# A change to a kernel

A Trainium2 kernel in Tile. Each change is traced through the code before it is run; then its result is given, and at the end why.

## The inputs

From the reference program:

~~~python
D_MODEL = 1024
BATCH = 1
SEQ = 2048
DEPTH = 1
CTX_LEN = 256
GRID_W = 64
ATT_HEADS = 8
ATT_KV_HEADS = 2
ATT_GROUP = ATT_HEADS // ATT_KV_HEADS
ATT_HEAD_DIM = 64
ATT_WIDTH = ATT_HEADS * ATT_HEAD_DIM
ATT_KV_WIDTH = ATT_KV_HEADS * ATT_HEAD_DIM
AXIS_DIM = ATT_HEAD_DIM // 2
ROPE_THETA = 10000.0
Q_BLOCK = 128
HG_HEADS = 4
HG_HEAD_DIM = 128
HG_WIDTH = HG_HEADS * HG_HEAD_DIM
MIX_WIDTH = ATT_WIDTH + HG_WIDTH
CHUNK = 64
D_FF = ((8 * D_MODEL // 3 + 255) // 256) * 256
EPS = 1e-6
IN_SIZES = (ATT_WIDTH, ATT_KV_WIDTH, ATT_KV_WIDTH, HG_WIDTH, HG_WIDTH, HG_WIDTH, HG_WIDTH, HG_WIDTH)
IN_COLS = sum(IN_SIZES)
IN_SPLIT_IDX = tuple(int(v) for v in np.cumsum(IN_SIZES)[:-1])
kernel_name = "hymba_gqa_hgrn2_prefix_dit_block"
_drawn_inputs = setup_inputs
def setup_inputs(seed: int = 0) -> dict:
    key = jax.random.key(seed)
    ks = jax.random.split(key, 17)
    nrm = lambda k, shape, s: jax.random.normal(k, shape, jnp.float32) * s
    return {
        "x": nrm(ks[0], (BATCH, SEQ, D_MODEL), 1.0),
        "c": nrm(ks[1], (BATCH, D_MODEL), 1.0),
        "ctx": nrm(ks[2], (BATCH, CTX_LEN, D_MODEL), 1.0),
        "c_ctx": nrm(ks[3], (D_MODEL,), 1.0),
        "w_mod": nrm(ks[4], (DEPTH, D_MODEL, 6 * D_MODEL), 0.5 * D_MODEL ** -0.5),
        "b_mod": nrm(ks[5], (DEPTH, 6 * D_MODEL), 0.02),
        "g_norm1": 1.0 + nrm(ks[6], (DEPTH, D_MODEL), 0.02),
        "w_in": nrm(ks[7], (DEPTH, D_MODEL, IN_COLS), D_MODEL ** -0.5),
        "g_q": 1.0 + nrm(ks[8], (DEPTH, ATT_HEAD_DIM), 0.02),
        "g_k": 1.0 + nrm(ks[9], (DEPTH, ATT_HEAD_DIM), 0.02),
        "lb_raw": nrm(ks[10], (DEPTH + 1, 2, HG_WIDTH), 0.5),
        "g_hg": 1.0 + nrm(ks[11], (DEPTH, HG_HEAD_DIM), 0.02),
        "w_out": nrm(ks[12], (DEPTH, MIX_WIDTH, D_MODEL), MIX_WIDTH ** -0.5),
        "g_norm2": 1.0 + nrm(ks[13], (DEPTH, D_MODEL), 0.02),
        "w_gu": nrm(ks[14], (DEPTH, D_MODEL, 2 * D_FF), D_MODEL ** -0.5),
        "w_down": nrm(ks[15], (DEPTH, D_FF, D_MODEL), D_FF ** -0.5),
        "g_final": 1.0 + nrm(ks[16], (D_MODEL,), 0.02),
    }
def setup_inputs(seed=0):
    import zlib
    import numpy as np
    out = dict(_drawn_inputs(seed))
    spreads = {}
    factors = {'ctx': 8.0,
     'c_ctx': 7.014,
     'g_norm1': 8.0,
     'g_q': 8.0,
     'g_k': 8.0,
     'lb_raw': 8.0,
     'g_hg': 8.0,
     'g_norm2': 8.0,
     'g_final': 2.861}
    for name, (base, spread) in spreads.items():
        noise = np.random.default_rng([zlib.crc32(name.encode()), seed]).standard_normal(out[name].shape)
        drawn = base * np.exp(spread * noise) if base else spread * noise
        out[name] = __import__('jax').numpy.asarray(drawn.astype(out[name].dtype))
    for name, factor in factors.items():
        out[name] = (out[name] * factor).astype(out[name].dtype)
    return out
~~~

## The kernel

This version passes the check below. Parts that the changes do not touch are left out, as marked.

~~~python
from contextlib import ExitStack
import numpy as np
import concourse.bass as bass
import concourse.tile as tile
from concourse import mybir
from concourse._compat import with_exitstack
F32 = mybir.dt.float32
F32R = mybir.dt.float32r
I32 = mybir.dt.int32
AF = mybir.ActivationFunctionType
ALU = mybir.AluOpType
AX = mybir.AxisListType
P = 128
D = 1024
KT = D // P
T = 2048
NC_TOK = 256
NTOK = T + NC_TOK
DFF = 2816
NFF = DFF // P
EPS = 1e-6
NH = 4
NCH = T // P
QSCALE = 128 ** -0.5
ASCALE = 64 ** -0.5
ROT = 4
RATE = 0.75
ARATE = 0.95
C_Q, C_K, C_HQ, C_I, C_FF, C_FB, C_G = 0, 512, 768, 1280, 1792, 2304, 2816
def rows_bcast(ap, n=P):
    return bass.AP(tensor=ap.tensor, offset=ap.offset, ap=[[0, n], [1, ap.size()]])
def strided(base, offset, dims):
    return bass.AP(
        tensor=base.tensor,
        offset=base.offset + offset,
        ap=[list(base.ap[0])] + [list(d) for d in dims],
    )
@with_exitstack
def block_kernel(ctx: ExitStack, tc: tile.TileContext, a: dict, out: bass.AP, dbg=None):
    nc = tc.nc
    PSUM = bass.MemoryType.PSUM
    f32v = lambda t: t.bitcast(F32)
    def pool(stack, name, bufs=1, space=None, side=None):
        kw = dict(name=name, bufs=bufs, reuse_waits="tile", side=side)
        if space is not None:
            kw["space"] = space
        return stack.enter_context(tc.tile_pool(**kw))
    def dram(name, shape):
        return tc.dram_tile(list(shape), F32, name=name)
# ... lines 50 to 52 left out
    s_i = [dram(f"s_i{j}", [NTOK, 256]) for j in range(2)]
    s_g = [dram(f"s_g{j}", [T, 256]) for j in range(2)]
# ... lines 55 to 60 left out
    s_hg = [dram(f"s_hg{h}", [T, P]) for h in range(NH)]
    s_x1 = dram("s_x1", [T, D])
    cst = pool(ctx, "cst")
    ident = cst.tile([P, P], F32, name="ident")
    nc.sync.dma_start(ident, a["k_ident"])
    identr = cst.tile([P, P], F32R, name="identr")
    nc.vector.tensor_copy(identr, ident)
    mhalf = cst.tile([P, 8], F32, name="mhalf")
    nc.gpsimd.memset(mhalf, -0.5)
    modc = cst.tile([P, 6, KT], F32, name="modc")
    gcol = cst.tile([P, 2, KT], F32, name="gcol")
    lbc = cst.tile([P, 2, 8], F32, name="lbc")
    def rstd_from(sp, ss, n, width, name):
        ms = sp.tile([P, width], F32, tag="ms", name=f"ms_{name}")
        nc.vector.tensor_scalar(ms, ss, 1.0 / n, EPS, op0=ALU.mult, op1=ALU.add)
        rs = sp.tile([P, width], F32, tag="rs", name=f"rs_{name}")
        nc.gpsimd.tensor_tensor(rs, ms, mhalf[:, :width], op=ALU.pow)
        return rs
    ones = cst.tile([P, 1], F32, name="ones")
    nc.gpsimd.memset(ones, 1.0)
    sc = cst.tile([P, KT, 2], F32, name="sc")
    seg = lambda r, c0: modrow[r, c0 * D:(c0 + 1) * D].rearrange("(k p) -> k p", p=P)
    w_mod_r = a["w_mod"][0].rearrange("(p k) c -> p k c", k=KT)
    def mod_store(sp, pm, j, rows):
        bm = sp.tile([2, 256], F32, tag="bm", name=f"bm{j}", bufs=1)
        nc.sync.dma_start(bm[:rows], bass.AP(
            tensor=a["b_mod"].tensor, offset=a["b_mod"].offset + j * 256,
            ap=[[0, rows], [1, 256]]))
        nc.vector.tensor_tensor(bm[:rows], bm[:rows], pm, op=ALU.add)
        nc.sync.dma_start(modrow[:rows, j * 256:(j + 1) * 256], bm[:rows])
    def columns(sp, ps, name, srcs, dst):
        n = sum(v.shape[0] for v in srcs)
        rw = sp.tile([32, P], F32, tag="rw", name=f"rw_{name}", bufs=1)
        o = 0
        for v in srcs:
            nc.sync.dma_start(rw[o:o + v.shape[0]], v)
            o += v.shape[0]
        pt = ps.tile([P, 512], F32, tag="t", name=f"pt_{name}")
        nc.tensor.transpose(pt[:, :n], rw[:n], ident[:n, :n])
        nc.vector.tensor_copy(dst, pt[:, :n])
    with ExitStack() as st:
        wmp = pool(st, "wmp", 5)
        sm = pool(st, "sm0", 2)
        ps_m = pool(st, "ps_m", 2, PSUM)
        ps_t = pool(st, "ps_t0", 2, PSUM)
        cc = sm.tile([P, KT, 2], F32, name="cc", bufs=1)
# ... lines 107 to 109 left out
        for j in range(8):
            wm = wmp.tile([P, KT, 256], F32, tag="wm", name=f"wm{j}")
            nc.sync.dma_start(wm, w_mod_r[:, :, j * 256:(j + 1) * 256])
            pm = ps_m.tile([P, 512], F32, tag="mm", name=f"pm{j}")
# ... lines 114 to 116 left out
            mod_store(sm, pm[:2, :256], j, 2)
# ... lines 118 to 120 left out
        columns(sm, ps_t, "m1", [seg(0, 1), seg(0, 0), seg(1, 1), seg(1, 0)],
                modc[:, 0:4, :].rearrange("p a k -> p (a k)"))
# ... lines 123 to 125 left out
        lr = sm.tile([P, 2, 8], F32, name="lr", bufs=1)
        columns(sm, ps_t, "lb", [a["lb_raw"][l].rearrange("d (h p) -> (d h) p", p=P) for l in range(2)],
                lr.rearrange("p a k -> p (a k)"))
        lm = sm.tile([P, 8], F32, name="lm", bufs=1)
# ... lines 130 to 137 left out
    with ExitStack() as st:
        wst_p = pool(st, "wst", 1, side="right")
        xp = ExitStack()
        xpp = pool(xp, "xp", 4, side="right")
        hTp = pool(st, "hT")
        sizes = [256, 512, 512, 512, 512]
        hT = [
            [hTp.tile([P, KT, n], F32R, name=f"hT{w}{b}") for w in "hl"]
# ... lines 146 to 149 left out
        sm = pool(st, "sm", 4)
        ps_mm = pool(st, "ps_mm", 4, PSUM)
        ps_t = pool(st, "ps_t", 2, PSUM)
        with ExitStack() as p1:
            ps_j = pool(p1, "ps_j", 1, PSUM)
            off = 0
            for b, n in enumerate(sizes):
# ... lines 157 to 160 left out
                for j in range(n // P):
                    xt = xpp.tile([P, D], F32, tag="xt", name=f"xt{b}_{j}")
                    nc.sync.dma_start(xt, src[j * P:(j + 1) * P, :])
                    jk = ps_j.tile([P, D], F32, tag="jk", name=f"jk{b}_{j}")
                    ss = sm.tile([P, 1], F32, tag="ss", name=f"ss{b}_{j}")
# ... lines 166 to 170 left out
                for k in range(KT):
                    pt = ps_t.tile([P, 512], F32, tag="t", name=f"xT{b}_{k}")
                    for j, xt in enumerate(xs):
                        nc.tensor.transpose(pt[:, j * P:(j + 1) * P], xt[:, k * P:(k + 1) * P], ident)
                    hh = ev.tile([P, 512], F32, tag="ev", name=f"h{b}_{k}")
# ... lines 176 to 178 left out
                    nc.gpsimd.tensor_tensor(hT[b][1][:, k, :], hh[:, :n], f32v(hT[b][0][:, k, :]),
                                            op=ALU.subtract)
# ... lines 181 to 185 left out
        ghg = qp.tile([P, P], F32, name="ghg")
        nc.sync.dma_start(ghg, rows_bcast(a["g_hg"]))
        gqk = qp.tile([P, 2, 64], F32, name="gqk")
# ... lines 189 to 191 left out
        def mod_chunk(j):
            wm = wst_p.tile([P, KT, 256], F32, tag="wst", name=f"wm{j}")
            nc.sync.dma_start(wm, w_mod_r[:, :, j * 256:(j + 1) * 256])
            yield
            acc = sm.tile([P, 256], F32, tag="macc", name=f"macc{j}", bufs=1)
# ... lines 197 to 202 left out
            pm = ps_t.tile([P, 512], F32, tag="t", name=f"pm{j}")
# ... lines 204 to 206 left out
        def load_w(pieces):
            i = nchunk[0]
            nchunk[0] += 1
            ws = wst_p.tile([P, KT, 256], F32, tag="wst", name=f"ws{i}")
# ... lines 211 to 216 left out
            wh = wp.tile([P, KT, 256], F32R, tag="wh", name=f"wh{i}")
            wl = wp.tile([P, KT, 256], F32R, tag="wl", name=f"wl{i}")
# ... lines 219 to 221 left out
        def mm_cols(pm, w, b, c0):
            n = sizes[b]
            for k in range(KT):
                for i, (wi, hi) in enumerate(((0, 0), (0, 1), (1, 0))):
                    nc.tensor.matmul(pm[:, :n], w[wi][:, k, c0:c0 + P], hT[b][hi][:, k, :],
                                     start=(k == 0 and i == 0), stop=(k == KT - 1 and i == 2))
        def mm_rows(pm, w, b, j):
            for k in range(KT):
                for i, (wi, hi) in enumerate(((0, 0), (1, 0), (0, 1))):
                    nc.tensor.matmul(pm, hT[b][hi][:, k, j * P:(j + 1) * P], w[wi][:, k, :],
                                     start=(k == 0 and i == 0), stop=(k == KT - 1 and i == 2))
        def jobs_hq(c, w):
            for b in range(1, 5):
                for j in range(2):
                    pm = ps_mm.tile([P, 512], F32, tag="mm", name=f"hq{c}{b}{j}")
                    mm_cols(pm, w, b, j * P)
                    e = ev.tile([P, 512], F32, tag="ev", name=f"hqe{c}{b}{j}")
                    nc.scalar.activation(e, pm, AF.Silu)
                    nc.sync.dma_start(s_hq[c * 2 + j][:, (b - 1) * 512:b * 512], e)
                    yield
        def jobs_f(h, w):
            t0 = 0
            for b, n in enumerate(sizes):
                ft = evF.tile([P, 512, 2], F32, tag="ft", name=f"ft{h}{b}")
                for d in range(2):
                    pm = ps_mm.tile([P, 512], F32, tag="mm", name=f"f{h}{b}{d}")
                    mm_cols(pm, w, b, d * P)
                    e = ev.tile([P, 512], F32, tag="ev", name=f"fe{h}{b}{d}")
# ... lines 250 to 257 left out
        def tiles_of(ctx_too):
            t = 0
            for b, n in enumerate(sizes):
                for j in range(n // P):
                    if b or ctx_too:
                        yield b, j, t
                    t += 1
        def jobs_i(c, w):
            for b, j, t in tiles_of(True):
                pm = ps_mm.tile([P, 512], F32, tag="mm", name=f"i{c}_{t}")
                mm_rows(pm[:, :256], w, b, j)
                e = ev.tile([P, 512], F32, tag="ev", name=f"ie{c}_{t}")
                nc.scalar.activation(e[:, :256], pm[:, :256], AF.Copy)
                nc.sync.dma_start(s_i[c][t * P:(t + 1) * P, :], e[:, :256])
                yield
        def jobs_g(c, w):
            for b, j, t in tiles_of(False):
                pm = ps_mm.tile([P, 512], F32, tag="mm", name=f"g{c}_{t}")
                mm_rows(pm[:, :256], w, b, j)
                e = ev.tile([P, 512], F32, tag="ev", name=f"ge{c}_{t}")
                nc.scalar.activation(e[:, :256], pm[:, :256], AF.Silu)
                e3 = e[:, :256].rearrange("p (h v) -> p h v", v=P)
                nc.vector.tensor_tensor(e3, e3, ghg[:, None, :].to_broadcast([P, 2, P]), op=ALU.mult)
                nc.sync.dma_start(s_g[c][(t - 2) * P:(t - 1) * P, :], e[:, :256])
                yield
        def jobs_q(c, w):
            for b, j, t in tiles_of(False):
                pm = ps_mm.tile([P, 512], F32, tag="mm", name=f"q{c}_{t}")
                mm_rows(pm[:, :256], w, b, j)
                e = ev.tile([P, 512], F32, tag="ev", name=f"qe{c}_{t}")
                nc.scalar.activation(e[:, :256], pm[:, :256], AF.Copy)
                nc.sync.dma_start(s_qraw[c, (t - 2) * P:(t - 1) * P, :], e[:, :256])
                yield
        def jobs_kv(_, w):
            for b, j, t in tiles_of(True):
                pm = ps_mm.tile([P, 512], F32, tag="mm", name=f"kv_{t}")
                mm_rows(pm[:, :256], w, b, j)
                e = ev.tile([P, 512], F32, tag="ev", name=f"ke_{t}")
# ... lines 296 to 304 left out
        def qk_side(t, c):
# ... lines 306 to 310 left out
            e = qp.tile([P, 512], F32, tag="qe", name=f"e{name}", bufs=2)
# ... lines 312 to 314 left out
            if lt is not None:
                cs = sm.tile([P, 2, 64], F32, tag="cs", name=f"cs{name}", bufs=2)
# ... lines 317 to 320 left out
            ss = sm.tile([P, 4], F32, tag="ss4", name=f"ss{name}")
# ... lines 322 to 342 left out
            if isq:
                for pr in range(2):
                    sk = qp.tile([P, 2, 2, 2, 64], F32R, tag="sk", name=f"s{name}{pr}")
# ... lines 346 to 352 left out
                    pt = ps_q.tile([P, 512], F32R, tag="pq", name=f"p{name}{pr}")
# ... lines 354 to 356 left out
                    qo = ev.tile([P, 512], F32, tag="ev", name=f"o{name}{pr}")
# ... lines 358 to 360 left out
            else:
                sk = qp.tile([P, 2, 2, 2, 64], F32R, tag="sk", name=f"s{name}")
# ... lines 363 to 366 left out
                pt = ps_q.tile([P, 512], F32R, tag="pq", name=f"p{name}")
# ... lines 368 to 374 left out
        side = []
        active = []
        def pump(n):
            while side and len(active) < n:
                active.append(side.pop(0))
            for gen in list(active):
                if next(gen, 0) == 0:
                    active.remove(gen)
# ... lines 383 to 391 left out
        for i, (f, c, _) in enumerate(steps):
# ... lines 393 to 413 left out
    with ExitStack() as st:
        kvp = pool(st, "kvp", 1, side="right")
        qpl = pool(st, "qpl", 2, side="right")
        op = pool(st, "op", 2, side="right")
        sm = pool(st, "sma", 8, side="right")
        tp = pool(st, "tp", 2, side="right")
        pp = pool(st, "pp", 4, side="right")
        ps_s = pool(st, "ps_s", 2, PSUM)
        ps_t = pool(st, "ps_tt", 1, PSUM)
        ps_av = pool(st, "ps_av", 1, PSUM)
        ps_f = pool(st, "ps_f", 4, PSUM)
        NKT = NTOK // P
        hst = ExitStack()
        hc = pool(hst, "hc")
        hp = pool(hst, "hp", 1)
        kp = pool(hst, "kp", 5)
        up = pool(hst, "up", 1)
        smh = pool(hst, "smh", 4)
        mask = hc.tile([P, 7, P], I32, name="mask")
        for lv in range(7):
            mf = up.tile([P, P], F32, tag="kt", name=f"mf{lv}", bufs=2)
# ... lines 435 to 437 left out
        def rot():
            nrot[0] += 1
            return nc.vector if nrot[0] % ROT == 0 else nc.gpsimd
        def hg_unit(h, u, V, S, units):
# ... lines 442 to 444 left out
            F = up.tile([P, 512, 2], F32, tag="F", name=f"F{h}{u}", bufs=1)
            nc.sync.dma_start(F[:, :n, :].rearrange("p t d -> p (t d)"),
                              s_f[h][:, t0 * 2:(t0 + n) * 2])
            M = up.tile([P, 512], F32, tag="M", name=f"M{h}{u}_0", bufs=2)
            C = up.tile([P, 512], F32, tag="C", name=f"C{h}{u}_0", bufs=2)
# ... lines 450 to 454 left out
            A = Q = None
            if u:
                A = kp.tile([P, 512], F32, tag="A", name=f"A{h}{u}", bufs=4)
                Q = kp.tile([P, 2, 512], F32, tag="Q", name=f"Q{h}{u}", bufs=4)
                q = up.tile([P, 512], F32, tag="q", name=f"q{h}{u}", bufs=1)
                nc.sync.dma_start(q, s_hq[h][:, (u - 1) * 512:u * 512])
                kk = up.tile([P, 512], F32, tag="o", name=f"kk{h}{u}", bufs=1)
# ... lines 462 to 464 left out
                pa = ps_f.tile([P, 512], F32, tag="f", name=f"pd{h}{u}")
# ... lines 466 to 471 left out
            for lv in range(7):
                hs = 1 << lv
                nb = n // hs
                if u:
                    pa = ps_f.tile([P, 512], F32, tag="f", name=f"pa{h}{u}{lv}")
# ... lines 477 to 485 left out
                M2 = up.tile([P, 512], F32, tag="M", name=f"M{h}{u}_{lv + 1}", bufs=2)
                C2 = up.tile([P, 512], F32, tag="C", name=f"C{h}{u}_{lv + 1}", bufs=2)
# ... lines 488 to 506 left out
                T2 = up.tile([P, nb // 2, 2], F32, tag=f"T{lv}", name=f"T{h}{u}_{lv}",
                             bufs=6 if lv == 6 else 1)
# ... lines 509 to 513 left out
            for d in range(2):
                pk = ps_f.tile([P, 512], F32, tag="f", name=f"pk{h}{u}{d}")
# ... lines 516 to 518 left out
                kt = up.tile([P, 512], F32, tag="kt", name=f"kt{h}{u}{d}", bufs=2)
                nc.scalar.activation(kt[:, :n], pk[:, :n], AF.Copy)
                KTs.append(kt)
            ps = ps_f.tile([P, 512], F32, tag="f", name=f"psf{h}{u}")
# ... lines 523 to 533 left out
            ps = ps_f.tile([P, 512], F32, tag="f", name=f"psb{h}{u}")
# ... lines 535 to 537 left out
            dSb = kp.tile([P, 4, P], F32, tag="dS", name=f"dS{h}{u}")
# ... lines 539 to 541 left out
        def recurrence():
            for h in range(NH):
                V = hp.tile([P, NTOK // P, P], F32, tag="V", name=f"V{h}")
                nc.sync.dma_start(V, s_i[h // 2][:, (h % 2) * P:(h % 2 + 1) * P]
                                  .rearrange("(t p) v -> p t v", p=P))
                S = hp.tile([P, NTOK // P + 1, P], F32, tag="S", name=f"S{h}")
                units = {}
                for u in range(5):
                    yield from hg_unit(h, u, V, S, units)
                Sb = smh.tile([P, P], F32, tag="Sb", name=f"Sb{h}_c")
                _, _, Tt, dSb = units[0]
                nc.vector.scalar_tensor_tensor(Sb, dSb[:, 1, :], Tt[:, 0, 1:2], dSb[:, 0, :],
                                               op0=ALU.mult, op1=ALU.add)
                for u in range(4, 0, -1):
                    A, Q, Tt, dSb = units[u]
                    po = ps_f.tile([P, 512], F32, tag="f", name=f"po{h}{u}")
                    for c in range(3, -1, -1):
                        g = (u - 1) * 4 + c
                        cs = slice(c * P, (c + 1) * P)
                        nc.tensor.matmul(po[:, cs], A[:, cs], V[:, g + 2, :], start=True, stop=False)
                        nc.tensor.matmul(po[:, cs], Q[:, 1, cs], S[:, g + 2, :], start=False, stop=False)
                        nc.tensor.matmul(po[:, cs], Q[:, 0, cs], Sb, start=False, stop=True)
                        if g:
                            Sn = smh.tile([P, P], F32, tag="Sb", name=f"Sb{h}_{g}")
                            nc.vector.scalar_tensor_tensor(Sn, Sb, Tt[:, c, 1:2], dSb[:, c, :],
                                                           op0=ALU.mult, op1=ALU.add)
                            Sb = Sn
                    o = up.tile([P, 512], F32, tag="o", name=f"o{h}{u}", bufs=1)
                    o3 = o.rearrange("p (c v) -> p c v", v=P)
                    p3 = po.rearrange("p (c v) -> p c v", v=P)
                    nc.scalar.activation(o, po, AF.Square)
                    ss = smh.tile([P, 4], F32, tag="ss4", name=f"sso{h}{u}")
                    nc.vector.tensor_reduce(ss, o3, axis=AX.X, op=ALU.add)
                    rs = rstd_from(smh, ss, P / QSCALE ** 2, 4, f"o{h}{u}")
                    nc.vector.tensor_scalar(rs, rs, QSCALE, None, op0=ALU.mult)
                    gt = up.tile([P, 4, P], F32, tag="gt", name=f"gt{h}{u}", bufs=1)
                    nc.sync.dma_start(gt, s_g[h // 2][(u - 1) * 512:u * 512, (h % 2) * P:(h % 2 + 1) * P]
                                      .rearrange("(c p) v -> p c v", p=P))
                    nc.vector.tensor_tensor(o3, p3, rs[:, :, None].to_broadcast([P, 4, P]), op=ALU.mult)
                    nc.gpsimd.tensor_tensor(o3, o3, gt, op=ALU.mult)
                    nc.sync.dma_start(s_hg[h][(u - 1) * 512:u * 512].rearrange("(c p) v -> p c v", p=P), o3)
                    yield
        SEG = [(o, min(512, NTOK - o)) for o in range(0, NTOK, 512)]
        NSEG = len(SEG)
        def load_kv(g, b):
            K = kvp.tile([P, NTOK], F32R, tag="K", name=f"K{g}_{b}")
            V = kvp.tile([P, NKT, P], F32R, tag="V", name=f"V{g}_{b}")
            nc.sync.dma_start(f32v(K), s_k[g])
            nc.sync.dma_start(f32v(V), s_v[g].rearrange("(t p) v -> p t v", p=P))
            return K, V
        def att_scores(it):
            b, qt, g, pr, kv = it["key"]
            nm = f"{qt}_{g}_{pr}"
            qs = qpl.tile([P, 2, 2, P], F32R, tag="qs", name=f"qs{nm}")
            nc.sync.dma_start(f32v(qs.rearrange("p a h t -> p (a h t)")), s_q[g][qt, pr])
            ls = sm.tile([P, 2, NSEG], F32, tag="ls", name=f"ls{nm}", bufs=3)
            fac = sm.tile([P, 2, NSEG], F32, tag="fac", name=f"fac{nm}", bufs=3)
            it.update(ls=ls, fac=fac, pr=[])
            for hh in range(2):
                pt = pp.tile([P, NTOK], F32, tag="pr", name=f"pr{nm}{hh}")
                neg = sm.tile([P, NSEG], F32, tag="neg", name=f"neg{nm}{hh}", bufs=2)
                for i, (k0, n) in enumerate(SEG):
                    s = ps_s.tile([P, 512], F32, tag="s", name=f"s{nm}{hh}{i}")
# ... lines 605 to 607 left out
                    mx = sm.tile([P, 1], F32, tag="mx", name=f"mx{nm}{hh}{i}", bufs=2)
# ... lines 609 to 624 left out
        def att_values(it):
            b, qt, g, pr, kv = it["key"]
            nm = f"{qt}_{g}_{pr}"
            av = ps_av.tile([P, 256], F32, tag="av", name=f"av{nm}")
            late = []
            def product(k2, ph, pl):
                for i in range(2):
                    kt = 2 * k2 + i
                    cs = slice(i * 256, (i + 1) * 256)
                    nc.tensor.matmul(av, kv[1][:, kt, :], ph[:, cs], start=(kt == 0), stop=False)
                    nc.tensor.matmul(av, kv[1][:, kt, :], pl[:, cs], start=False, stop=(kt == NKT - 1))
            for k2 in range(NKT // 2):
                pt = ps_t.tile([P, 512], F32, tag="t", name=f"pt{nm}_{k2}")
# ... lines 638 to 641 left out
                ph = tp.tile([P, 512], F32R, tag="ph", name=f"ph{nm}_{k2}")
                pl = tp.tile([P, 512], F32R, tag="pl", name=f"pl{nm}_{k2}")
# ... lines 644 to 650 left out
            ot = op.tile([P, 256], F32, tag="ot", name=f"ot{nm}", bufs=1)
            nc.scalar.activation(ot, av, AF.Copy)
            po = ps_t.tile([P, 512], F32, tag="t", name=f"po{nm}")
            for hh in range(2):
                nc.tensor.transpose(po[:, hh * P:(hh + 1) * P], ot[:, hh * P:(hh + 1) * P], ident)
            li = sm.tile([P, 2], F32, tag="li", name=f"li{nm}", bufs=2)
# ... lines 657 to 659 left out
            oo = op.tile([P, 2, 64], F32, tag="oo", name=f"oo{nm}")
# ... lines 661 to 692 left out
        def att_step():
            return next(att, -1) is not None
        rec = recurrence()
        debt = 0.0
# ... lines 697 to 710 left out
        rowp = pool(st, "rowp", 2)
        yp = pool(st, "yp", 7)
        gst = pool(st, "gst", 2)
        gw = pool(st, "gw", 2)
        dstp = pool(st, "dst", 1)
        dw = pool(st, "dw", 2)
# ... lines 717 to 719 left out
        def row(ap, name):
            r = rowp.tile([P, D], F32, tag="row", name=name)
            nc.sync.dma_start(r, rows_bcast(ap))
            return r
        def split_rows(src, nm):
            ws = dstp.tile([P, D], F32, tag="ds", name=f"ds{nm}")
            nc.sync.dma_start(ws, src)
            dh = dw.tile([P, D], F32R, tag="dh", name=f"dh{nm}")
            dl = dw.tile([P, D], F32R, tag="dl", name=f"dl{nm}")
            nc.scalar.activation(dh, ws, AF.Copy)
            nc.gpsimd.tensor_tensor(dl, ws, f32v(dh), op=ALU.subtract)
            return dh, dl
        def out_proj(b, h2):
            gate1 = row(modrow[0, 2 * D:3 * D], f"gate1_{b}")
            for s in range(2):
                mh = pp.tile([P, KT, 256], F32R, tag="pr", name=f"mh{b}{s}")
                ml = pp.tile([P, KT, 256], F32R, tag="pr", name=f"ml{b}{s}")
                toks = [b * 4 + s * 2 + j for j in range(2)]
                for j, t in enumerate(toks):
                    rw = slice(t * P, (t + 1) * P)
                    mx = yp.tile([P, D], F32, tag="y", name=f"mix{t}")
# ... lines 741 to 744 left out
                    for kk in range(2):
                        pt = ps_f.tile([P, 512], F32, tag="f", name=f"mt{t}_{kk}")
# ... lines 747 to 755 left out
                py = [[ps_f.tile([P, 512], F32, tag="f", name=f"y{t}_{hf}") for hf in range(2)]
                      for t in toks]
                for k in range(KT):
                    wh, wl = split_rows(a["w_out"][0, k * P:(k + 1) * P, :], f"o{b}{s}{k}")
# ... lines 760 to 769 left out
                for j, t in enumerate(toks):
                    rw = slice(t * P, (t + 1) * P)
                    xt = yp.tile([P, D], F32, tag="y", name=f"xr{t}")
                    nc.sync.dma_start(xt, a["x"][0, rw, :])
                    x1 = yp.tile([P, D], F32, tag="y", name=f"x1_{t}")
# ... lines 775 to 779 left out
                    ss = smf.tile([P, 1], F32, tag="ss", name=f"ss2_{t}")
# ... lines 781 to 785 left out
                for kk in range(KT // 2):
                    pt = ps_f.tile([P, 512], F32, tag="f", name=f"nt{b}{s}{kk}")
# ... lines 788 to 792 left out
                    hh = tmp.tile([P, 512], F32, tag="sa", name=f"h2{b}{s}{kk}")
# ... lines 794 to 804 left out
        GRP = 2
        def feed_forward(b, h2):
            ys = [yp.tile([P, D], F32, tag="y", name=f"yy{b}_{j}") for j in range(4)]
            grp = []
            for ff in range(NFF):
                nm = f"{b}_{ff}"
                gws = []
                for ab in range(2):
                    ws = gst.tile([P, KT, P], F32, tag="gs", name=f"gs{nm}{ab}")
                    c0 = ab * DFF + ff * P
                    nc.sync.dma_start(ws, a["w_gu"][0, :, c0:c0 + P].rearrange("(k p) c -> p k c", p=P))
                    wh = gw.tile([P, KT, P], F32R, tag="gh", name=f"gh{nm}{ab}")
                    wl = gw.tile([P, KT, P], F32R, tag="gl", name=f"gl{nm}{ab}")
# ... lines 818 to 821 left out
                hh = hid.tile([P, 512], F32R, tag="hh", name=f"hh{nm}")
                hl = hid.tile([P, 512], F32R, tag="hl", name=f"hl{nm}")
                pg = []
                for ab in range(2):
                    p = ps_f.tile([P, 512], F32, tag="f", name=f"pg{nm}{ab}")
# ... lines 827 to 832 left out
                t = tmp.tile([P, 512], F32, tag="sa", name=f"sa{nm}")
                nc.scalar.activation(t, pg[0], AF.Silu)
                nc.vector.tensor_tensor(t, pg[1], t, op=ALU.mult)
# ... lines 836 to 842 left out
                if last:
                    gate2 = row(modrow[0, 5 * D:6 * D], f"gate2_{b}")
                    gfin = row(a["g_final"], f"gfin_{b}")
                    for j in range(4):
                        t = b * 4 + j
                        x1 = yp.tile([P, D], F32, tag="y", name=f"xf{t}")
# ... lines 849 to 851 left out
                for j in range(4):
                    ts_ = slice(j * P, (j + 1) * P)
                    for hf in range(2):
                        cs = slice(hf * 512, (hf + 1) * 512)
                        pd = ps_f.tile([P, 512], F32, tag="f", name=f"pd{nm}{j}{hf}")
# ... lines 857 to 866 left out
                        else:
                            t = tmp.tile([P, 512], F32, tag="sa", name=f"g2{nm}{j}{hf}")
# ... lines 869 to 871 left out
                    if last:
                        t = b * 4 + j
                        rw = slice(t * P, (t + 1) * P)
                        jk = yp.tile([P, D], F32, tag="y", name=f"jk{t}")
                        ss = smf.tile([P, 1], F32, tag="ss", name=f"ssf{t}")
# ... lines 877 to 881 left out
        for b in range(4):
            h2 = [h2p.tile([P, KT, 512], F32R, tag=f"h2{w}", name=f"h2{w}{b}") for w in "hl"]
            busy = b < 3
            debt = 0.0
            for stage in (out_proj(b, h2), feed_forward(b, h2)):
                for dt in stage:
                    debt += dt * ARATE
# ... lines 889 to 893 left out
def _constants():
    inv = np.float32(10000.0) ** (-np.arange(0, 32, 2, dtype=np.float32) / np.float32(32))
    row = np.repeat(np.arange(T // 64, dtype=np.float32), 64)
    col = np.tile(np.arange(64, dtype=np.float32), T // 64)
# ... lines 898 to 907 left out
_INS = ["x", "c", "ctx", "c_ctx", "w_mod", "b_mod", "g_norm1", "w_in", "g_q", "g_k", "lb_raw",
        "g_hg", "w_out", "g_norm2", "w_gu", "w_down", "g_final"]
_OUTS = [((1, T, D), "float32")]
def kernel(**inputs):
# ... lines 912 to 917 left out
    for name, arr in given.items():
        arrays[f"in_{name}_dram"] = arr
        args[name] = nc.dram_tensor(f"in_{name}_dram", arr.shape, mybir.dt.from_np(arr.dtype),
                                    kind="ExternalInput").ap()
    outs = [nc.dram_tensor(f"out_{i}_dram", s, mybir.dt.from_np(np.dtype(d)), kind="ExternalOutput").ap()
            for i, (s, d) in enumerate(_OUTS)]
    with tile.TileContext(nc) as tc:
# ... lines 925 to 928 left out
~~~

## The check

Each version is built for the chip and then run in the instruction-level simulator with its race detector on. The run must end, and the outputs must be finite and agree with the reference within bounds. A version can fail by a data race, a semaphore race, a deadlock, NaN or inf, wrong values, a read of memory that it has not written, or a refusal by the build. The simulator fills memory that was never written with NaN and refuses most reads of bytes that still belong to an earlier tile. Tile gives a tile its slot at its first write; tiles of one tag take their slots in the order in which the code first writes them, while other ready work may be reordered; a deadlock over slots is found when the kernel is built.

## Change 1, to the kernel above

~~~diff
--- before.py
+++ after.py
@@ -25,7 +25,8 @@
 ASCALE = 64 ** -0.5
 ROT = 4
 RATE = 0.75
-ARATE = 0.95
+ARATE = 0.8
+PRATE = 1.6
 C_Q, C_K, C_HQ, C_I, C_FF, C_FB, C_G = 0, 512, 768, 1280, 1792, 2304, 2816
 def rows_bcast(ap, n=P):
     return bass.AP(tensor=ap.tensor, offset=ap.offset, ap=[[0, n], [1, ap.size()]])
@@ -412,12 +413,13 @@
         nc.vector.scalar_tensor_tensor(modc[:, 4, :], modc[:, 4, :], 1.0, gcol[:, 1, :],
                                        op0=ALU.add, op1=ALU.mult)
     with ExitStack() as st:
-        kvp = pool(st, "kvp", 1, side="right")
-        qpl = pool(st, "qpl", 2, side="right")
-        op = pool(st, "op", 2, side="right")
-        sm = pool(st, "sma", 8, side="right")
-        tp = pool(st, "tp", 2, side="right")
         pp = pool(st, "pp", 4, side="right")
+        att_st = ExitStack()
+        kvp = pool(att_st, "kvp", 1, side="right")
+        qpl = pool(att_st, "qpl", 2, side="right")
+        op = pool(att_st, "op", 2, side="right")
+        sm = pool(att_st, "sma", 8, side="right")
+        tp = pool(att_st, "tp", 2, side="right")
         ps_s = pool(st, "ps_s", 2, PSUM)
         ps_t = pool(st, "ps_tt", 1, PSUM)
         ps_av = pool(st, "ps_av", 1, PSUM)
@@ -425,8 +427,8 @@
         NKT = NTOK // P
         hst = ExitStack()
         hc = pool(hst, "hc")
-        hp = pool(hst, "hp", 1)
-        kp = pool(hst, "kp", 5)
+        hp = pool(hst, "hp", 2)
+        kp = pool(hst, "kp", 7)
         up = pool(hst, "up", 1)
         smh = pool(hst, "smh", 4)
         mask = hc.tile([P, 7, P], I32, name="mask")
@@ -442,11 +444,11 @@
             n = 256 if u == 0 else 512
             nch = n // P
             t0 = 0 if u == 0 else 256 + (u - 1) * 512
-            F = up.tile([P, 512, 2], F32, tag="F", name=f"F{h}{u}", bufs=1)
+            F = up.tile([P, 512, 2], F32, tag="F", name=f"F{h}{u}", bufs=2)
             nc.sync.dma_start(F[:, :n, :].rearrange("p t d -> p (t d)"),
                               s_f[h][:, t0 * 2:(t0 + n) * 2])
-            M = up.tile([P, 512], F32, tag="M", name=f"M{h}{u}_0", bufs=2)
-            C = up.tile([P, 512], F32, tag="C", name=f"C{h}{u}_0", bufs=2)
+            M = up.tile([P, 512], F32, tag="M", name=f"M{h}{u}_0", bufs=4)
+            C = up.tile([P, 512], F32, tag="C", name=f"C{h}{u}_0", bufs=4)
             pair = "p (j s) -> p j s"
             nc.scalar.activation(M[:, :n].rearrange(pair, s=2), strided(F[:], 0, [[4, n // 2], [3, 2]]),
                                  AF.Identity, scale=-1.0, bias=1.0)
@@ -454,9 +456,9 @@
                                  AF.Identity, scale=-1.0, bias=1.0)
             A = Q = None
             if u:
-                A = kp.tile([P, 512], F32, tag="A", name=f"A{h}{u}", bufs=4)
-                Q = kp.tile([P, 2, 512], F32, tag="Q", name=f"Q{h}{u}", bufs=4)
-                q = up.tile([P, 512], F32, tag="q", name=f"q{h}{u}", bufs=1)
+                A = kp.tile([P, 512], F32, tag="A", name=f"A{h}{u}", bufs=5)
+                Q = kp.tile([P, 2, 512], F32, tag="Q", name=f"Q{h}{u}", bufs=5)
+                q = up.tile([P, 512], F32, tag="q", name=f"q{h}{u}", bufs=2)
                 nc.sync.dma_start(q, s_hq[h][:, (u - 1) * 512:u * 512])
                 kk = up.tile([P, 512], F32, tag="o", name=f"kk{h}{u}", bufs=1)
                 nc.gpsimd.tensor_tensor(kk, M, C, op=ALU.add)
@@ -483,8 +485,8 @@
                         A.rearrange("p (c t) -> p c t", t=P),
                         mask[:, lv, None, :].to_broadcast([P, 4, P]),
                         pa.rearrange("p (c t) -> p c t", t=P))
-                M2 = up.tile([P, 512], F32, tag="M", name=f"M{h}{u}_{lv + 1}", bufs=2)
-                C2 = up.tile([P, 512], F32, tag="C", name=f"C{h}{u}_{lv + 1}", bufs=2)
+                M2 = up.tile([P, 512], F32, tag="M", name=f"M{h}{u}_{lv + 1}", bufs=4)
+                C2 = up.tile([P, 512], F32, tag="C", name=f"C{h}{u}_{lv + 1}", bufs=4)
                 if nb >= 4:
                     g4 = nb // 4
                     odim = [[4 * hs, g4], [3 * hs, 2], [1, hs]]
@@ -505,7 +507,7 @@
                     rot().tensor_tensor(Q4[:, 0, :, 0, :], Q4[:, 0, :, 0, :],
                                         T3[:, :, 1, 1][:, :, None].to_broadcast(sh), op=ALU.mult)
                 T2 = up.tile([P, nb // 2, 2], F32, tag=f"T{lv}", name=f"T{h}{u}_{lv}",
-                             bufs=6 if lv == 6 else 1)
+                             bufs=8 if lv == 6 else 2)
                 T3 = Tt[:, :nb, :].rearrange("p (j s) d -> p j s d", s=2)
                 nc.vector.tensor_tensor(T2, T3[:, :, 0, :], T3[:, :, 1, :], op=ALU.mult)
                 M, C, Tt = M2, C2, T2
@@ -516,7 +518,7 @@
                 for c in range(nch):
                     src = (M, C)[(c + d) % 2]
                     nc.tensor.transpose(pk[:, c * P:(c + 1) * P], src[:, c * P:(c + 1) * P], ident)
-                kt = up.tile([P, 512], F32, tag="kt", name=f"kt{h}{u}{d}", bufs=2)
+                kt = up.tile([P, 512], F32, tag="kt", name=f"kt{h}{u}{d}", bufs=3)
                 nc.scalar.activation(kt[:, :n], pk[:, :n], AF.Copy)
                 KTs.append(kt)
             ps = ps_f.tile([P, 512], F32, tag="f", name=f"psf{h}{u}")
@@ -539,48 +541,75 @@
             nc.scalar.activation(dSb[:, :nch, :].rearrange("p c v -> p (c v)"), ps[:, :n], AF.Copy)
             units[u] = A, Q, Tt, dSb
             yield
+        def head_out(h, V, S, units):
+            Sb = smh.tile([P, P], F32, tag="Sb", name=f"Sb{h}_c")
+            _, _, Tt, dSb = units[0]
+            nc.vector.scalar_tensor_tensor(Sb, dSb[:, 1, :], Tt[:, 0, 1:2], dSb[:, 0, :],
+                                           op0=ALU.mult, op1=ALU.add)
+            for u in range(4, 0, -1):
+                A, Q, Tt, dSb = units[u]
+                po = ps_f.tile([P, 512], F32, tag="f", name=f"po{h}{u}")
+                for c in range(3, -1, -1):
+                    g = (u - 1) * 4 + c
+                    cs = slice(c * P, (c + 1) * P)
+                    nc.tensor.matmul(po[:, cs], A[:, cs], V[:, g + 2, :], start=True, stop=False)
+                    nc.tensor.matmul(po[:, cs], Q[:, 1, cs], S[:, g + 2, :], start=False, stop=False)
+                    nc.tensor.matmul(po[:, cs], Q[:, 0, cs], Sb, start=False, stop=True)
+                    if g:
+                        Sn = smh.tile([P, P], F32, tag="Sb", name=f"Sb{h}_{g}")
+                        nc.vector.scalar_tensor_tensor(Sn, Sb, Tt[:, c, 1:2], dSb[:, c, :],
+                                                       op0=ALU.mult, op1=ALU.add)
+                        Sb = Sn
+                o = up.tile([P, 512], F32, tag="o", name=f"o{h}{u}")
+                o3 = o.rearrange("p (c v) -> p c v", v=P)
+                p3 = po.rearrange("p (c v) -> p c v", v=P)
+                nc.scalar.activation(o, po, AF.Square)
+                ss = smh.tile([P, 4], F32, tag="ss4", name=f"sso{h}{u}")
+                nc.vector.tensor_reduce(ss, o3, axis=AX.X, op=ALU.add)
+                rs = rstd_from(smh, ss, P / QSCALE ** 2, 4, f"o{h}{u}")
+                nc.vector.tensor_scalar(rs, rs, QSCALE, None, op0=ALU.mult)
+                gt = up.tile([P, 4, P], F32, tag="gt", name=f"gt{h}{u}", bufs=1)
+                nc.sync.dma_start(gt, s_g[h // 2][(u - 1) * 512:u * 512, (h % 2) * P:(h % 2 + 1) * P]
+                                  .rearrange("(c p) v -> p c v", p=P))
+                yield
+                nc.vector.tensor_tensor(o3, p3, rs[:, :, None].to_broadcast([P, 4, P]), op=ALU.mult)
+                nc.gpsimd.tensor_tensor(o3, o3, gt, op=ALU.mult)
+                nc.sync.dma_start(s_hg[h][(u - 1) * 512:u * 512].rearrange("(c p) v -> p c v", p=P), o3)
+                yield
         def recurrence():
-            for h in range(NH):
-                V = hp.tile([P, NTOK // P, P], F32, tag="V", name=f"V{h}")
-                nc.sync.dma_start(V, s_i[h // 2][:, (h % 2) * P:(h % 2 + 1) * P]
-                                  .rearrange("(t p) v -> p t v", p=P))
-                S = hp.tile([P, NTOK // P + 1, P], F32, tag="S", name=f"S{h}")
-                units = {}
-                for u in range(5):
-                    yield from hg_unit(h, u, V, S, units)
-                Sb = smh.tile([P, P], F32, tag="Sb", name=f"Sb{h}_c")
-                _, _, Tt, dSb = units[0]
-                nc.vector.scalar_tensor_tensor(Sb, dSb[:, 1, :], Tt[:, 0, 1:2], dSb[:, 0, :],
-                                               op0=ALU.mult, op1=ALU.add)
-                for u in range(4, 0, -1):
-                    A, Q, Tt, dSb = units[u]
-                    po = ps_f.tile([P, 512], F32, tag="f", name=f"po{h}{u}")
-                    for c in range(3, -1, -1):
-                        g = (u - 1) * 4 + c
-                        cs = slice(c * P, (c + 1) * P)
-                        nc.tensor.matmul(po[:, cs], A[:, cs], V[:, g + 2, :], start=True, stop=False)
-                        nc.tensor.matmul(po[:, cs], Q[:, 1, cs], S[:, g + 2, :], start=False, stop=False)
-                        nc.tensor.matmul(po[:, cs], Q[:, 0, cs], Sb, start=False, stop=True)
-                        if g:
-                            Sn = smh.tile([P, P], F32, tag="Sb", name=f"Sb{h}_{g}")
-                            nc.vector.scalar_tensor_tensor(Sn, Sb, Tt[:, c, 1:2], dSb[:, c, :],
-                                                           op0=ALU.mult, op1=ALU.add)
-                            Sb = Sn
-                    o = up.tile([P, 512], F32, tag="o", name=f"o{h}{u}", bufs=1)
-                    o3 = o.rearrange("p (c v) -> p c v", v=P)
-                    p3 = po.rearrange("p (c v) -> p c v", v=P)
-                    nc.scalar.activation(o, po, AF.Square)
-                    ss = smh.tile([P, 4], F32, tag="ss4", name=f"sso{h}{u}")
-                    nc.vector.tensor_reduce(ss, o3, axis=AX.X, op=ALU.add)
-                    rs = rstd_from(smh, ss, P / QSCALE ** 2, 4, f"o{h}{u}")
-                    nc.vector.tensor_scalar(rs, rs, QSCALE, None, op0=ALU.mult)
-                    gt = up.tile([P, 4, P], F32, tag="gt", name=f"gt{h}{u}", bufs=1)
-                    nc.sync.dma_start(gt, s_g[h // 2][(u - 1) * 512:u * 512, (h % 2) * P:(h % 2 + 1) * P]
-                                      .rearrange("(c p) v -> p c v", p=P))
-                    nc.vector.tensor_tensor(o3, p3, rs[:, :, None].to_broadcast([P, 4, P]), op=ALU.mult)
-                    nc.gpsimd.tensor_tensor(o3, o3, gt, op=ALU.mult)
-                    nc.sync.dma_start(s_hg[h][(u - 1) * 512:u * 512].rearrange("(c p) v -> p c v", p=P), o3)
-                    yield
+            def stream():
+                for h in range(NH):
+                    V = hp.tile([P, NTOK // P, P], F32, tag="V", name=f"V{h}")
+                    nc.sync.dma_start(V, s_i[h // 2][:, (h % 2) * P:(h % 2 + 1) * P]
+                                      .rearrange("(t p) v -> p t v", p=P))
+                    S = hp.tile([P, NTOK // P + 1, P], F32, tag="S", name=f"S{h}")
+                    units = {}
+                    for u in range(5):
+                        yield hg_unit(h, u, V, S, units), None
+                    yield head_out(h, V, S, units), units
+            pending = stream()
+            live = []
+            more = True
+            while live or more:
+                while more and len(live) < 2:
+                    nxt = next(pending, None)
+                    if nxt is None:
+                        more = False
+                        break
+                    gen, units = nxt
+                    if units is not None:
+                        while len(units) < 5:
+                            for g in list(live):
+                                if next(g, 0) == 0:
+                                    live.remove(g)
+                                else:
+                                    yield
+                    live.append(gen)
+                for g in list(live):
+                    if next(g, 0) == 0:
+                        live.remove(g)
+                    else:
+                        yield
         SEG = [(o, min(512, NTOK - o)) for o in range(0, NTOK, 512)]
         NSEG = len(SEG)
         def load_kv(g, b):
@@ -721,13 +750,14 @@
             r = rowp.tile([P, D], F32, tag="row", name=name)
             nc.sync.dma_start(r, rows_bcast(ap))
             return r
-        def split_rows(src, nm):
-            ws = dstp.tile([P, D], F32, tag="ds", name=f"ds{nm}")
+        def split_rows(src, nm, alt=False):
+            sp, stg, wp, tg = (gst, "gs", gw, "g") if alt else (dstp, "ds", dw, "d")
+            ws = sp.tile([P, D], F32, tag=stg, name=f"ds{nm}")
             nc.sync.dma_start(ws, src)
-            dh = dw.tile([P, D], F32R, tag="dh", name=f"dh{nm}")
-            dl = dw.tile([P, D], F32R, tag="dl", name=f"dl{nm}")
+            dh = wp.tile([P, D], F32R, tag=f"{tg}h", name=f"dh{nm}")
+            dl = wp.tile([P, D], F32R, tag=f"{tg}l", name=f"dl{nm}")
             nc.scalar.activation(dh, ws, AF.Copy)
-            nc.gpsimd.tensor_tensor(dl, ws, f32v(dh), op=ALU.subtract)
+            (nc.vector if alt else nc.gpsimd).tensor_tensor(dl, ws, f32v(dh), op=ALU.subtract)
             return dh, dl
         def out_proj(b, h2):
             gate1 = row(modrow[0, 2 * D:3 * D], f"gate1_{b}")
@@ -756,7 +786,7 @@
                 py = [[ps_f.tile([P, 512], F32, tag="f", name=f"y{t}_{hf}") for hf in range(2)]
                       for t in toks]
                 for k in range(KT):
-                    wh, wl = split_rows(a["w_out"][0, k * P:(k + 1) * P, :], f"o{b}{s}{k}")
+                    wh, wl = split_rows(a["w_out"][0, k * P:(k + 1) * P, :], f"o{b}{s}{k}", alt=(k % 2 == 1))
                     for j in range(2):
                         ts_ = slice(j * P, (j + 1) * P)
                         for hf in range(2):
@@ -831,8 +861,9 @@
                     pg.append(p)
                     yield 5.2
                 t = tmp.tile([P, 512], F32, tag="sa", name=f"sa{nm}")
-                nc.scalar.activation(t, pg[0], AF.Silu)
-                nc.vector.tensor_tensor(t, pg[1], t, op=ALU.mult)
+                nc.scalar.activation(t, pg[0], AF.Tanh, scale=0.5)
+                nc.vector.scalar_tensor_tensor(t, t, 1.0, pg[0], op0=ALU.add, op1=ALU.mult)
+                nc.vector.scalar_tensor_tensor(t, t, 0.5, pg[1], op0=ALU.mult, op1=ALU.mult)
                 nc.scalar.activation(hh, t, AF.Copy)
                 nc.vector.tensor_tensor(hl, t, f32v(hh), op=ALU.subtract)
                 grp.append((hh, hl, dh, dl))
@@ -883,9 +914,13 @@
             h2 = [h2p.tile([P, KT, 512], F32R, tag=f"h2{w}", name=f"h2{w}{b}") for w in "hl"]
             busy = b < 3
             debt = 0.0
-            for stage in (out_proj(b, h2), feed_forward(b, h2)):
+            if b == 3:
+                att_st.close()
+                gw = pool(st, "gw3", 4, side="right")
+                gst = pool(st, "gst3", 4, side="right")
+            for stage, rate in ((out_proj(b, h2), PRATE), (feed_forward(b, h2), ARATE)):
                 for dt in stage:
-                    debt += dt * ARATE
+                    debt += dt * rate
                     while busy and debt >= 1:
                         debt -= 1
                         busy = not att_step()
~~~

### Trace

1. The diff, hunk by hunk.
- ARATE becomes 0.8 and PRATE 1.6 is new.
- `pp` opens first on the right side. `kvp`, `qpl`, `op`, `sma` and `tp` move to `att_st`.
- `hp` goes 1→2, `kp` 5→7.
- `F` 2, `M`/`C` 4, `A`/`Q` 5, `q` 2, `T0..T5` 2, `T6` 8, `kt` 3.
- The head's output part becomes `head_out`, with a yield between `gt` and the product. `recurrence` drives up to two generators.
- `split_rows` gains `alt`, which uses `gst`/`gw` and VectorE.
- Silu becomes Tanh plus two VectorE instructions.
- At `b == 3`, `att_st` closes and `gw3`, `gst3` open on the right.

2. Does closing `att_st` respect stack order? On the right side, `pp` lies below the five attention pools, and nothing printed opens above them on the right before the close. `gw3` and `gst3` then sit above `pp` and leave before it. `busy = b < 3`, so block 3 takes no attention step. The end of attention for b=2 lies in left-out lines 889-893. On printed lines the order holds.

3. Do the generators see the new pools? `gw` and `gst` are locals of `block_kernel`, rebound in the same scope. The generators made at b=3 run after the rebinding, so `split_rows` and `feed_forward` take them from `gw3`/`gst3`. Earlier tiles keep their own slots.

4. Space in the recurrence phase, bytes per partition.
- Right: `pp` 4×9216=36864, `kvp` 18432, `qpl` 4096, `op` 1024+1024=2048, `tp` 8192. Sum 69632, plus `sma` small tiles of about 0.6 KiB.
- Left: visible `cst` 1472, mask 3584, `hp` 2×(9216+9728)=37888, `kp` 10240+20480+14336=45056.
- `up`: F 8192, M 8192, C 8192, q 4096, o 2048, kt 6144, gt 2048, which is 38912. `T0..T6`: 4096+2048+1024+512+256+128+256=8320. `smh` 2048+384=2432.
- Left sum 137664. Total 207296 plus about 0.6 KiB, against about 208 KiB (224 KiB less 16 KiB, as the Trainium skill's SBUF page gives it). It fits on visible lines with about 5 KiB over.

5. Space at b=3.
- Right: 36864 + `gw3` 4×2×4096=32768 + `gst3` 16384 = 86016.
- Left: `rowp` 8192, `yp` 28672, `gst` 8192, `gw` 16384, `dst` 4096, `dw` 16384, sum 81920. `h2p` at least 32768. `hid` must hold two of `hh` and `hl` for `GRP = 2`, at least 8192. `tmp` at least 2048. `cst` 1472.
- Total at least 212416, which is about 400 below about 212,800. The depths of `hid`, `tmp` and `smf` are in left-out lines. A second `tmp` buffer would bring 214464, over the limit. The lines shown do not prove an overflow, so this stays the largest open risk. The lower bound fits.

6. Tag `kt`: `mf` still says `bufs=2`, while the transposed tile says `bufs=3`. Could the builder object, or keep two? With two slots the third write waits for the first tile's release, as in the old code. Whether a mixed depth is refused is unknown builder behaviour. It is left open, with little weight.

7. Recurrence driver, first trips. `live` becomes [unit(0,0), unit(0,1)] and both advance in turn. Each unit holds at most M_lv and M_{lv+1}, so two units hold 4 of 4. `C` is alike. `T_lv` lives until the next level, two units, 2 of 2. The printed context places level work before the `KTs` loop. The yields inside it are left out.

8. Does `head_out` start before its data exists? `while len(units) < 5` drives `live` until `units[4]` is stored, and `units[u]` is set before the final yield. Removal runs over `list(live)`, so it is safe. `head_out(0)` then reads `units[0]` and 4..1, all traced.
`S` for unit u+1 continues state written by unit u. Interleaving two units of one head could trace a read before its write. The forward chain is in left-out lines 523-533, after `psf`. Unit u is always placed ahead of u+1 in `live`, and both start level 0 in the same round, or u earlier, so u reaches its chain first if the unit with `u` = 0 has no more yields than the others. Nothing printed contradicts it.

9. Could slot order lock head 0 against head 1? `head_out` has 8 yields, and its last matmuls (u=1) come at its seventh resumption. `A(1,2)` would be the sixth `A` and needs one of `A(0,1)` to `A(0,4)` free; the head reads `A(0,4)` first and `A(0,1)` last. Unit(1,0) starts one round after the head. With two or more yields per unit, unit(1,2) starts at round 8 or later, after the head's seventh. Only a unit with a single yield would put `A(1,2)` ahead of the head's last matmuls. The count is in left-out lines; seven levels of work suggest more. `T6` needs 5 plus up to 3, so 8 suffices. `dS` has 7.

10. `o` across the new yield: Square and the reduction finish before the product overwrites `o`. `kk` of the same tag waits for release by tile. `po` holds one of four `ps_f` banks during the yield, and three remain for the one live unit. `V` and `S` of the next head use the second `hp` slot. Head 2 waits for head 0, finished long before. This closes.

11. Alternating `split_rows`: `gs`, `gh`, `gl` tiles are 4096 bytes in both shapes. For odd k, `wh`/`wl` are read within the same k, so two slots rotate. All four `ps_f` banks hold `py`, but this path needs none. VectorE subtracting in SBUF is legal and writes F32R as GpSimd did.

12. Gate arithmetic: t=tanh(x/2), then (t+1)·x, then (0.5·t)·y, which is silu(x)·y. Each `scalar_tensor_tensor` has one SBUF and one PSUM tensor, within the one-PSUM-input limit on the Trainium skill's PSUM page. In-place elementwise is the same element. Tanh saturates, so it stays finite, and the cancellation at negative x is about 1e-7 of |x|.

13. PRATE 1.6 only moves more attention steps into `out_proj`. The shared `pr` tag: if a score tile waits for `mh`, the matmuls that read `mh` need `dw`, `gw` and `ps_f`, none of which attention holds. The reverse wait needs `tp`, `ps_tt` and `ps_av`, which `out_proj` does not hold. No cycle appears.

14. Weighing. No printed line gives a certain fault. First in rank is a build refusal for space at `gst3` (lower bound about 400 bytes under the limit), then the `kt` depth mismatch, then a slot cycle at the head boundary. The riskiest new access is the head's delayed read of `po` and `o` past a yield, closed by tile release and the spare banks. The forecast is a pass, with real doubt about space.

Verdict before the run: it passes the check (chance of passing: 63 in 100).

### Result

The version was refused by the build.

~~~text
AssertionError: In a pool, same tags must have the same bufs, align_bytes and offset, but bufs 3 != 2 or align_bytes 32 != 32 or offset None != None for kt
  line 960, in kernel: block_kernel(tc, args, outs[0])
  line 731, in block_kernel: if next(rec, 0) == 0:
  line 609, in recurrence: if next(g, 0) == 0:
  line 521, in hg_unit: kt = up.tile([P, 512], F32, tag="kt", name=f"kt{h}{u}{d}", bufs=3)
~~~

## Trying a fix

Step 6 of the trace found this fault. The message's 3 is the transposed `kt` tile at line 521; its 2 is `mf`, built earlier with `bufs=2`. The repair must give tag `kt` one depth; raising `mf` keeps the change's third slot.

~~~diff
--- before.py
+++ after.py
@@ -434,5 +434,5 @@
         mask = hc.tile([P, 7, P], I32, name="mask")
         for lv in range(7):
-            mf = up.tile([P, P], F32, tag="kt", name=f"mf{lv}", bufs=2)
+            mf = up.tile([P, P], F32, tag="kt", name=f"mf{lv}", bufs=3)
             nc.sync.dma_start(mf, a["k_mask"][:, lv, :])
             nc.vector.tensor_copy(mask[:, lv, :], mf)
~~~

Both printed users of `kt` now name 3. The space total of step 4 already counted three slots of 2048 bytes, so nothing grows. In tag `o`, `kk` names 1 and the new `o` takes the default of `up`, also 1. The refusal came before block 3, so the total of step 5, only about 400 bytes under the limit as a lower bound, is untested; it remains the main risk. Chance of passing: 62 in 100.

The patched version was refused by the build.

~~~text
ValueError: Not enough space for pool "gst3" with 16 kb per partition, max_allocated=0 in MemoryType.SB. There was 10.21875 kb per partition left
  Pool allocated at kernel.py:48
  line 960, in kernel: block_kernel(tc, args, outs[0])
~~~

### A second try, on top of the first

The depth refusal on `kt` is gone; a space fault it hid now shows. `gst3` asks 16 kb, four `gs` tiles of 4096 bytes, and 10.21875 kb remain, so 5.78125 kb are missing. The change set this off at `b == 3`: `gw3` at depth 4 takes 32 kb for `gh` and `gl` beside the old `gst` and `gw`, which stay open on the left. Likely the depths of `hid`, `tmp` and `smf` in left-out lines make up what step 5 lacked. A repair must free at least 5.78125 kb. Depth 3 for `gst3` would still need 12 kb, and depth 2 would return to the old depth. Taking `gw3` from 4 to 3 frees 8 kb and leaves both pools deeper than the originals' 2.

~~~diff
--- before.py
+++ after.py
@@ -917,5 +917,5 @@
             if b == 3:
                 att_st.close()
-                gw = pool(st, "gw3", 4, side="right")
+                gw = pool(st, "gw3", 3, side="right")
                 gst = pool(st, "gst3", 4, side="right")
             for stage, rate in ((out_proj(b, h2), PRATE), (feed_forward(b, h2), ARATE)):
~~~

With `gw3` at 24 kb, 18.21875 kb remain for the 16 kb of `gst3`, so 2.21875 kb are over. Three slots per tag cover the two `gh` and two `gl` tiles of one `ff` step, for which two already sufficed, so no slot cycle is added. The build had not reported on scheduling yet: the interleaved recurrence and the right-side reuse after `att_st` closes stay open. They weigh less than the space did. Chance of passing: 77 in 100.

The patched version passed the check.

The run confirms that one depth for `kt` and depth 3 for `gw3` pass the check; the patched version was not run on a chip. The patch cures both refusals and gives up one of the two extra slots per tag in `gw3`. The second try says a repair "must free at least 5.78125 kb"; false, since `gst3` at depth 2 asks 8 kb and fits unfreed. Its `hid`, `tmp` and `smf` depths are guesses at left-out lines.

## Why change 1 failed

Two build rules decide the case, and each message reports one of them broken. Within one pool, all tiles of one tag share one slot count, so every `tile()` call on the tag has to give the same depth. Before the change both `kt` calls named the same depth, and that agreement protected them.

The second rule is that a pool takes, per partition, the sum over its tags of depth times the largest tile, and this has to fit beside every pool still open on either side. Before the change there were no `gw3` and `gst3`. Closing `att_st` frees only the attention pools; rebinding the names `gw` and `gst` does not close the pools they named before.

On a chip. The build refuses this version, so no program exists and nothing reaches a chip.

The trace in hindsight. Step 6 found the pair, quoted both depths, and then left it as "unknown builder behaviour" with "little weight". Its suggestion that `kt` might keep two slots was an assumption. The printed code held a hint: `M` with `M2` and `C` with `C2` are raised together, and only `mf` was left behind. Step 14 was false in saying that no printed line gives a certain fault, for both `kt` lines are printed.

Step 5 named the second fault as the largest open risk but closed on "The lower bound fits". A lower bound about 400 bytes under the limit leaves almost no room for what the left-out lines may hold. The second message shows a shortfall of 5.78125 kb, or 5920 bytes. The need is thus about 6,300 bytes above step 5's lower bound. Such a sum cannot support a forecast that the space suffices.

To carry over. When a change alters `bufs`, `align_bytes` or `offset` on a tag, or the default depth of its pool, search the same pool for every other `tile()` call with that tag, setup loops included, and treat unequal values as a build refusal. When it opens or deepens pools, add up every pool still open beside them, and do not take a lower bound that barely fits as proof of space.
